# A change to a kernel

A Trainium2 kernel in Tile. Each change is traced through the code before it is run; then its result is given, and at the end why.

## The inputs

From the reference program:

~~~python
D_MODEL = 1024
BATCH = 1
SEQ = 1024
DEPTH = 1
EPS = 1e-6
POOL_WINDOWS = (2, 4, 8, 16)
N_POOL_GROUPS = len(POOL_WINDOWS)
POOL_WIDTH = D_MODEL // 2
POOL_GC = POOL_WIDTH // N_POOL_GROUPS
HEAD_DIM = 64
N_Q_HEADS = (D_MODEL // 2) // HEAD_DIM
N_KV_HEADS = 2
GROUP = N_Q_HEADS // N_KV_HEADS
ATTN_WIDTH = N_Q_HEADS * HEAD_DIM
KV_WIDTH = N_KV_HEADS * HEAD_DIM
WINDOW = 128
BLOCK = 128
NEG_INF = -1e30
ROPE_THETA = 500000.0
ROT_DIM = HEAD_DIM // 4
N_BRANCHES = 2
GATE_WIDTH = N_BRANCHES * D_MODEL
IN_SPLITS = (POOL_WIDTH, POOL_WIDTH + ATTN_WIDTH, POOL_WIDTH + ATTN_WIDTH + KV_WIDTH,
             POOL_WIDTH + ATTN_WIDTH + 2 * KV_WIDTH)
IN_WIDTH = POOL_WIDTH + ATTN_WIDTH + 2 * KV_WIDTH + GATE_WIDTH
D_FF = 4 * D_MODEL
kernel_name = "hybrid_pool_swa_sink_gated_block"
_drawn_inputs = setup_inputs
def setup_inputs(seed: int = 0) -> dict:
    key = jax.random.key(seed)
    ks = jax.random.split(key, 16)
    nrm = jax.random.normal
    f32 = jnp.float32
    def gain(k):
        return 1.0 + 0.1 * nrm(k, (DEPTH, D_MODEL), f32)
    return {
        "x": nrm(ks[0], (BATCH, SEQ, D_MODEL), f32),
        "g_mix_pre": gain(ks[1]),
        "w_in": nrm(ks[2], (DEPTH, D_MODEL, IN_WIDTH), f32) * D_MODEL ** -0.5,
        "b_in": 0.02 * nrm(ks[3], (DEPTH, IN_WIDTH), f32),
        "w_pool": nrm(ks[4], (DEPTH, N_POOL_GROUPS, POOL_GC, POOL_GC), f32) * POOL_GC ** -0.5,
        "pool_scale": 1.0 + 0.1 * nrm(ks[5], (DEPTH, POOL_WIDTH), f32),
        "attn_sinks": 0.5 * nrm(ks[6], (DEPTH, N_Q_HEADS), f32),
        "w_branch_pool": nrm(ks[7], (DEPTH, POOL_WIDTH, D_MODEL), f32) * POOL_WIDTH ** -0.5,
        "w_branch_attn": nrm(ks[8], (DEPTH, ATTN_WIDTH, D_MODEL), f32) * ATTN_WIDTH ** -0.5,
        "w_out": nrm(ks[9], (DEPTH, D_MODEL, D_MODEL), f32) * D_MODEL ** -0.5,
        "g_mix_post": gain(ks[10]),
        "g_mlp_pre": gain(ks[11]),
        "w_up": nrm(ks[12], (DEPTH, D_MODEL, D_FF), f32) * D_MODEL ** -0.5,
        "w_down": nrm(ks[13], (DEPTH, D_FF, D_MODEL), f32) * D_FF ** -0.5,
        "g_mlp_post": gain(ks[14]),
    }
def setup_inputs(seed=0):
    import zlib
    import numpy as np
    out = dict(_drawn_inputs(seed))
    spreads = {}
    factors = {'b_in': 3.3, 'attn_sinks': 8.0}
    for name, (base, spread) in spreads.items():
        noise = np.random.default_rng([zlib.crc32(name.encode()), seed]).standard_normal(out[name].shape)
        drawn = base * np.exp(spread * noise) if base else spread * noise
        out[name] = __import__('jax').numpy.asarray(drawn.astype(out[name].dtype))
    for name, factor in factors.items():
        out[name] = (out[name] * factor).astype(out[name].dtype)
    return out
~~~

## The kernel

This version passes the check below. Parts that the changes do not touch are left out, as marked.

~~~python
import numpy as np
from contextlib import ExitStack
import concourse.bass as bass
import concourse.tile as tile
from concourse import mybir
from concourse._compat import with_exitstack
F32 = mybir.dt.float32
F32R = mybir.dt.float32r
AF = mybir.ActivationFunctionType
ALU = mybir.AluOpType
AX = mybir.AxisListType
P = 128
S = 1024
D = 1024
NT = S // P
NK = D // P
# ... lines 17 to 26 left out
PASSES = ((0, 0), (0, 1), (1, 0))
# ... lines 28 to 40 left out
def block_kernel(ctx: ExitStack, tc, xt, x, consts, vecs, sinks, b_qkv, g_post, g_mlp, g_mlp_post,
# ... lines 42 to 45 left out
    bcp = ctx.enter_context(tc.tile_pool(name="bcp", bufs=2))
    st = ctx.enter_context(tc.tile_pool(name="st", bufs=3))
    wp = ctx.enter_context(tc.tile_pool(name="wp", bufs=6))
# ... lines 49 to 51 left out
    z_dram, y_dram, u_dram = (spill[i:j] for i, j in ((0, 16), (16, 20), (20, 24)))
    cnt = [0]
    def nm(s):
        cnt[0] += 1
        return f"{s}_{cnt[0]}"
    def stage(shape):
        return st.tile([P] + shape, F32, tag="st", name=nm("st"))
    def wslot(shape):
        return wp.tile([P] + shape, F32R, tag="wh", name=nm("wh"))
    yp_pool = tc.tile_pool(name="yy", bufs=4, side="right")
    yy = yp_pool.__enter__()
    ga_ = ctx.enter_context(tc.tile_pool(name="ga", bufs=6))
    ap_pool = tc.tile_pool(name="ap", bufs=1)
    ap_ = ap_pool.__enter__()
    def at(tag, bufs, shape, dt=F32):
        return ap_.tile([P] + shape, dt, tag=tag, name=nm(tag), bufs=bufs)
    def bank(tag, shape=None):
        return psum["pool"].tile([P] + (shape or [512]), F32, tag=tag, name=nm(tag), bufs=psum["bufs"][tag])
    def small(n=8, tag="sm"):
        return sp.tile([P, n], F32, tag=tag, name=nm(tag))
    def flat(t):
        return t.rearrange("p a b -> p (a b)")
    def f32(ap):
        return ap.bitcast(F32)
    def split(hi, lo, src, eng=dve, first=None):
        if first is None:
            act.copy(hi, src)
        else:
            first.tensor_copy(hi, src)
        eng.tensor_tensor(lo, src, f32(hi), ALU.subtract)
# ... lines 82 to 139 left out
    xpool = tc.tile_pool(name="xp", bufs=16, side="right", reuse_waits="tile")
    xp = xpool.__enter__()
# ... lines 142 to 144 left out
        for j, (xh, h) in enumerate(PASSES):
# ... lines 146 to 150 left out
        for j, (xh, h) in enumerate(PASSES):
# ... lines 152 to 170 left out
    for k in range(NK):
# ... lines 172 to 191 left out
        q = wslot([2, 512]) if k < 6 else ga_.tile([P, 2, 512], F32R, tag="ga", name=nm("wq"))
        if k % 2 == 0:
            wkv.append(ga_.tile([P, 2, 2, 256], F32R, tag="ga", name=nm("wkv")))
# ... lines 195 to 254 left out
    def post_qkv(n):
# ... lines 256 to 262 left out
        split(qt[:, 0, :], qt[:, 1, :], bt)
        ks = slice(n * P, (n + 1) * P)
        split(khi[:, ks], klo[:, ks], bk[:, :P])
        qts[n] = qt
        vf = at("vf", 3, [2, HD])
# ... lines 268 to 270 left out
        if n:
            dv = at("df", 1, [2, HD])
            pool.tensor_tensor(dv, vf, vfs.pop(n - 1), ALU.subtract)
# ... lines 274 to 281 left out
    def score(n, g):
# ... lines 283 to 285 left out
        if g == 0:
            scores[n] = at("s8", 3, [2, 4, P])
        s4 = scores[n][:, :, 2 * g:2 * g + 2, :]
        sb = bank("sc", [2, 2, 256])
        for i in range(2):
            m = 2 * g + i
            for j, (qx, kx) in enumerate(((0, klo), (1, khi), (0, khi))):
                for kv in range(2):
                    r = slice(kv * HD, (kv + 1) * HD)
                    pe.matmul(sb[:, kv, i, :nk], qt[r, qx, m * P:(m + 1) * P], kx[r, k0:k0 + nk],
                              start=j == 0, stop=j == 2)
        act.copy(s4, sb[:, :, :, nk - P:nk])
        prev[n, g] = s4, sb[:, :, :, :P] if n else wide(neg)
    prev, soft = {}, {}
    def score_prev(n, g):
        s4, other = prev.pop((n, g))
        dve.copy_predicated(s4, wide(from_prev), other)
# ... lines 303 to 315 left out
    def softmax_scale(n):
        s8, nmx, es, den = soft.pop(n)
# ... lines 318 to 321 left out
    def attend_t(n):
        s8 = scores.pop(n)
        pt = [at("s4", 4, [NH, P], F32R) for _ in range(2)]
# ... lines 325 to 328 left out
        split(*(flat(t) for t in pt), bs.rearrange("p a b k -> p (a b k)"))
        probs[n] = pt, None
    def attend_own(n):
        if n:
            pt = probs[n][0]
            pc = [at("s4", 4, [NH, P], F32R) for _ in range(2)]
# ... lines 335 to 338 left out
    def attend_v(n):
        pt, pc = probs.pop(n)
# ... lines 341 to 344 left out
        for j, (kv, v, p, ph) in enumerate(mms):
# ... lines 346 to 348 left out
        act.copy(flat(yt), flat(yb))
# ... lines 350 to 353 left out
    def attend_store(q, n, yt, kv, h, **how):
        q.dma_start(y_dram[:, kv * HD:(kv + 1) * HD, n * P:(n + 1) * P].rearrange("m p q -> p m q"),
                    yt[h * HD:(h + 1) * HD, kv, :].rearrange("p (m q) -> p m q", q=P), **how)
    def attend_sum(n):
        yt = halves.pop(n)
# ... lines 359 to 361 left out
    def make_rb():
        row = z_dram[0][0]
        nc.sync.dma_start(row.rearrange("(n p) -> p n", p=P), r1)
        nc.sync.dma_start(rb, row.unsqueeze(0).broadcast_to([P, S]))
    def load_w(src, shape):
        ws = stage(shape)
        nc.sync.dma_start(ws, src)
        hi, lo = wslot(shape), wslot(shape)
        split(hi, lo, ws)
        return hi, lo
    def mm_fm(bs, whi, wlo, rhs, nk):
        for k in range(nk):
            for th in range(2):
                for hl in range(2):
                    pe.matmul(bs[th], whi[:, k, :], rhs(k, hl, th), start=k == 0 and hl == 0, stop=False)
            for th in range(2):
                pe.matmul(bs[th], wlo[:, k, :], rhs(k, 0, th), start=False, stop=k == nk - 1)
    def xr(k, hl, th):
        return xs_[k][th][:, hl, :]
    OPERAND = {1: "B11", 2: "B21", 3: "B22", 4: "T4", 5: "T1", 6: "T2", 7: "T3"}
    class Pairs:
        def __init__(self, src, big, result, close_first, close0, close1, close_third):
# ... lines 384 to 387 left out
            self.X = {n: [None] * 4 for n in OPERAND.values()}
            self.raw, self.w, self.sums, self.f0, self.b1 = {}, {}, {}, {}, {}
        def load(self, f, t=None):
            t = stage([NK, P]) if t is None else t
            nc.sync.dma_start(t, self.src[f])
            self.raw[f] = t
        def operand(self, p, i):
            r0, r1_ = self.raw[2 * p], self.raw.get(2 * p + 1)
            if i in (5, 6, 3):
                if p not in self.sums:
                    self.sums[p] = ga_.tile([P, 2, 4, P], F32, tag="ga", name=nm("ws"))
                    dve.tensor_tensor(self.sums[p][:, 0], r1_[:, :4], r1_[:, 4:], ALU.add)
                src, s2 = self.sums[p][:, 0], self.sums[p][:, 1]
                if i == 6:
                    dve.tensor_tensor(s2, src, r0[:, :4], ALU.subtract)
                    src = s2
                elif i == 3:
                    src = r0[:, 4:]
                    dve.tensor_tensor(src, src, s2, ALU.subtract)
            elif i == 7:
                src = r0[:, :4]
                dve.tensor_tensor(src, r0[:, :4], r1_[:, :4], ALU.subtract)
            else:
                src = r0[:, :4] if i == 1 else r0[:, 4:] if i == 2 else r1_[:, 4:]
            t = self.big([2, 4, P]) if i in (5, 6, 7) and p else wslot([2, 4, P])
            split(t[:, 0], t[:, 1], src)
            self.w[p, i] = t[:, 0], t[:, 1]
        def both(self, p, i, j, src, tile_):
            hi, lo = tile_([2, 4, P]), tile_([2, 4, P])
            split(hi, lo, src)
            self.w[p, i], self.w[p, j] = (hi[:, 0], lo[:, 0]), (hi[:, 1], lo[:, 1])
        def sums56(self, p):
            r0, r1_ = self.raw[2 * p], self.raw[2 * p + 1]
            t = self.sums[p] = ga_.tile([P, 2, 4, P], F32, tag="ga", name=nm("ws"))
            dve.tensor_tensor(t[:, 0], r1_[:, :4], r1_[:, 4:], ALU.add)
            dve.tensor_tensor(t[:, 1], t[:, 0], r0[:, :4], ALU.subtract)
        def sums37(self, p):
            r0, r1_ = self.raw[2 * p], self.raw[2 * p + 1]
            dve.tensor_tensor(r0[:, 4:], r0[:, 4:], self.sums[p][:, 1], ALU.subtract)
            dve.tensor_tensor(r0[:, :4], r0[:, :4], r1_[:, :4], ALU.subtract)
        def split56(self, p, tile_):
            self.both(p, 5, 6, self.sums.pop(p), tile_)
        def split37(self, p, tile_):
            self.both(p, 7, 3, self.raw[2 * p].rearrange("p (a k) n -> p a k n", a=2), tile_)
        def prepare(self, p):
            self.load(2 * p)
            self.operand(p, 1)
            self.operand(p, 2)
        def mm(self, b, p, i, kts=range(4), after=False):
            w, xo = self.w[p, i], self.X[OPERAND[i]]
            for kt in kts:
                for j, (wh, xh) in enumerate(PASSES):
                    x_ = xo[kt][xh] if isinstance(xo[kt], tuple) else xo[kt][:, xh, :]
                    pe.matmul(b, w[wh][:, kt, :], x_, start=not after and kt == 0 and j == 0,
                              stop=kt == 3 and j == 2, skip_group_check=after)
        def m1(self, p, b, f=None, chain=None):
# ... lines 444 to 446 left out
            if chain is None:
                act.copy(self.f0[p][:, 512:], b)
            else:
                self.start(p, chain, b)
        def start(self, p, b, src=None):
            act.copy(b, self.f0[p][:, 512:] if src is None else src)
            self.chain[p] = b
        def m6(self, p):
            b = self.chain[p]
            self.mm(b, p, 6, after=True)
            act.copy(self.f0[p][:, 512:], b)
# ... lines 458 to 460 left out
        def m7(self, p, f1):
            b = self.chain[p]
            self.mm(b, p, 7, after=True)
            act.copy(f1[:, 512:], b)
            dve.tensor_tensor(f1[:, 512:], f1[:, 512:], self.fifth[p], ALU.add)
            self.f1[p] = f1
        def m4(self, p):
            b = self.chain.pop(p)
            self.mm(b, p, 4, after=True)
            self.close_third(2 * p + 1, self.f1.pop(p), b)
        def m3(self, p):
            f0, b = self.f0.pop(p), self.fifth.pop(p)
            u2 = f0[:, 512:]
            self.mm(b, p, 3, after=True)
            dve.tensor_tensor(u2, u2, b, ALU.add)
            self.close0(2 * p, f0)
        def m2(self, p):
            b = self.b1.pop(p)
            self.mm(b, p, 2, after=True)
            self.close_first(self.f0[p][:, :512], b)
        def rest(self, p, f1, b6, b7, b5, done=(), then=None, b4=None):
            f0 = self.f0.pop(p)
# ... lines 483 to 497 left out
            if b4 is None:
                self.mm(b7, p, 4, after=True)
# ... lines 500 to 504 left out
            self.mm(b5, p, 3, after=True)
# ... lines 506 to 509 left out
    def flush(todo):
        while todo:
            todo.pop(0)()
    def ar(shape):
        return ga_.tile([P] + shape, F32R, tag="ga", name=nm("ar"))
    def half(p, i):
        if i == 1:
            gt.f0[p] = ga_.tile([P, S], F32, tag="ga", name=nm("f0"))
        f, b = gt.f0[p], bank("mm")
        for kt in range(4):
            gt.mm(b, p, i, (kt,))
            if kt == 1:
                for th in range(2):
                    if hurry[0]:
                        due[th].append(lambda th=th: flush(between[th]))
                    else:
                        flush(between[th])
            yield 3 * 0.227
        act.copy(f[:, 512:] if i == 1 else f[:, :512], b)
        if i == 2:
            nc.sync.dma_start(f_spill(p), gt.f0.pop(p))
    def load_wb(gi):
        ws = stage([D])
        nc.sync.dma_start(ws, w_bp[gi])
        def parts():
            hi, lo = wb[gi] = wslot([D]), wslot([D])
            sc = vec[:, V_PS + gi:V_PS + gi + 1]
            act.activation(hi, ws, AF.Identity, scale=sc)
            dve.scalar_tensor_tensor(lo, ws, sc, f32(hi), ALU.mult, ALU.subtract)
        (lazy if gi > 1 else between[0]).append(parts)
    def wb_mm(gi):
        whi, wlo = wb[gi]
        t = ga_.tile([P, D], F32, tag="ga", name=nm("wt"))
        bs = [bank("mm") for _ in range(2)]
        for dj, b in enumerate(bs):
            if dj:
                yield 3 * 0.227
            for j, (ph, w) in enumerate(((0, whi), (1, whi), (0, wlo))):
                pe.matmul(b, wpts[0][:, ph, gi, :], w[:, dj * 512:(dj + 1) * 512], start=j == 0, stop=j == 2)
        for dj, b in enumerate(bs):
            act.copy(t[:, dj * 512:(dj + 1) * 512], b)
# ... lines 551 to 556 left out
    def others():
        for n in range(4, NT):
            bq[n] = bank("mm")
            for k in range(NK):
                mm_q(n, k, bq[n])
                if n == NT - 1 and k == 3:
                    flush(between[0])
                    flush(between[1])
                if k == NK - 1:
                    pre_q(n)
                yield 3 * 0.227
            if n == 5:
                gt.load(2 * spilled[0])
                between[0].append(lambda: gt.operand(spilled[0], 1))
            bkv[n] = bank("mm", [1, 256])
            for k in range(NK):
                mm_kv(n, k)
                if k == NK - 1:
# ... lines 575 to 577 left out
        gt.load(2 * spilled[1])
        steps = [(p, i) for p in spilled + (6, 7) for i in (1, 2)]
        for j, (p, i) in enumerate(steps[:16]):
            if j == 0:
                between[0].append(lambda: gt.operand(*steps[1]))
                between[0].append(lambda: gt.operand(*steps[2]))
            between[0].append(lambda j=j: gt.operand(*steps[j + 3]))
            if i == 1:
                gt.load(2 * steps[j + 4][0])
# ... lines 587 to 602 left out
            owed[0] -= c
    chains = {}
    def chain_start(gi):
        f = chains[gi][0]
        act.activation(f, f, AF.Identity, bias=vec[:, V_BU + gi:V_BU + gi + 1])
        nc.sync.dma_start(u_dram[gi], f)
        chains[gi] = f, 1
    def chain_steps(gis):
        for gi in gis:
            f, step = chains[gi]
            if gi % 2 == 0:
                t = g32([S])
            elif 2 * step < WINDOWS[gi]:
# ... lines 616 to 623 stand in the diff
        u = pool_raw[gi] = yy.tile([P, S], F32, tag="y", name=nm("d"))
        nc.sync.dma_start(u, u_dram[gi])
    def pool_diff(gi):
        w, (src, step), u = WINDOWS[gi], chains.pop(gi), pool_raw[gi]
        dve.scalar_tensor_tensor(u[:, w - 1:], src[:, w - 1:], 1.0 / w, u[:, w - 1:], ALU.mult, ALU.subtract)
        dve.tensor_tensor(src[:, :w - 1], src[:, :w - 1], cst[:, C_CNT:C_CNT + w - 1], ALU.mult)
        dve.tensor_tensor(u[:, :w - 1], src[:, :w - 1], u[:, :w - 1], ALU.subtract)
    def pool_split(gi):
        ysp[gi] = [flat(yp_tile([2, 512])) for _ in range(2)]
        split(*ysp[gi], pool_raw.pop(gi))
    def gate_first(f, b):
        act.copy(f, b)
    def gate_close(m, f):
        gate_finish(m, f)
    def gate_finish(m, f):
# ... lines 639 to 641 left out
        else:
            gate_sigmoid(m, f)
    def gate_sigmoid(m, f):
        act.activation(f, f, AF.Sigmoid, bias=vec[:, V_BG + m:V_BG + m + 1])
        nc.scalar.dma_start(z_dram[m], f)
    def gate_close_third(m, f, b):
        act.copy(f[:, :512], b)
        gate_close(m, f)
    def gate_result():
        return flat(yy.tile([P, 2, 512], F32, tag="y", name=nm("z")))
    gt = Pairs([w_g[i] for i in range(16)] + [w_u[i] for i in range(4)], ar, gate_result, gate_first, gate_close,
               gate_close, gate_close_third)
    raw_x = {}
    def load_x(kt, place):
        for k in (kt, 4 + kt):
            t = place()
            nc.sync.dma_start(t, xt[k])
            raw_x.setdefault(kt, []).append(t)
# ... lines 660 to 662 left out
    def sum_gate(kt):
        gb = vec[:, V_G + 4 + kt:V_G + 5 + kt]
        a0, a1, b0, b1 = (t[:, th * 512:(th + 1) * 512] for t in raw_x[kt] for th in range(2))
        dve.tensor_tensor(a0, a1, a0, ALU.subtract)
        dve.scalar_tensor_tensor(a1, b1, gb, a1, ALU.mult, ALU.subtract)
        dve.scalar_tensor_tensor(b1, b1, gb, a0, ALU.mult, ALU.subtract)
        dve.scalar_tensor_tensor(b0, b0, gb, b1, ALU.mult, ALU.subtract)
    def split_gate(kt, place):
        for names, src in zip((("T1", "T3"), ("T4", "T2")), raw_x.pop(kt)):
            hi, lo = place(), place()
            split(flat(hi), flat(lo), src)
            for i, n in enumerate(names):
                gt.X[n][kt] = hi[:, i, :], lo[:, i, :]
    for kt in range(4):
        for n, (k, th) in (("B11", (kt, 0)), ("B21", (4 + kt, 0)), ("B22", (4 + kt, 1))):
            gt.X[n][kt] = xs_[k][th]
    LOW, HIGH = range(4), range(4, 8)
    with tc.manual_schedule(engines={mybir.EngineType.PE, mybir.EngineType.DVE, mybir.EngineType.Activation}):
        rsqrt(r1, ssq[:, :NT], NT)
# ... lines 682 to 713 left out
        wps = stage([4, P])
        nc.sync.dma_start(wps, w_pool)
        wpt = yy.tile([P, 2, 4, P], F32R, tag="y", name="wpt")
        split(wpt[:, 0], wpt[:, 1], wps)
        wpts.append(wpt)
        fill(3.7)
        for n in range(NT):
# ... lines 721 to 723 left out
            if n + 1 < NT:
# ... lines 725 to 734 left out
            else:
                fill(4.0)
                split_gate(0, lambda: xp.tile([P, 2, 512], F32R, tag="x", name=nm("T")))
# ... lines 738 to 741 left out
            flush(due[0])
            flush(due[1])
            hurry[0] = n < NT - 3
            fill(1.2 if n < NT - 1 else 0.0)
            hurry[0] = False
            if n + 2 < NT:
                score_all(n + 2)
                score_prev(n + 2, 0)
                score_prev(n + 2, 1)
            flush(due[1])
            fill({5: 2.0, 6: 2.6, 7: 0.0}.get(n, 0.6))
            if n + 3 < NT:
                post_qkv(n + 3)
# ... lines 755 to 760 stand in the diff
                softmax_max(n + 2)
            if n:
                attend_sum(n - 1)
        gt.sums56(8)
        gt.sums37(8)
        fill(1e3)
        flush(between[0])
        flush(between[1])
        gt.operand(7, 2)
        gt.load(18)
        attend_sum(NT - 1)
    ap_pool.__exit__(None, None, None)
    psa_pool.__exit__(None, None, None)
    psum["pool"] = ctx.enter_context(tc.tile_pool(name="ps", bufs=4, space=bass.MemoryType.PSUM,
                                                reuse_waits="tile"))
    psum["bufs"] = {"at": 4, "mm": 4}
    gp_pool = tc.tile_pool(name="gp", bufs=17, reuse_waits="tile")
    gp = gp_pool.__enter__()
    def g32(shape):
        return gp.tile([P] + shape, F32, tag="g", name=nm("g"))
    def gr(shape):
        return gp.tile([P] + shape, F32R, tag="g", name=nm("gr"))
    def g_place():
        return g32([S])
    def load_f0(p):
        f = gt.f0[p] = ga_.tile([P, S], F32, tag="ga", name=nm("f0")) if 1 <= p <= 7 else g32([S])
        nc.sync.dma_start(f, f_spill(p))
        if p not in (6, 7):
            nc.gpsimd.dma_start(f[:, :512], f_spill(p)[:, 512:], accum_op=ALU.add)
    def xp_tile(shape):
        return xp.tile([P] + shape, F32R, tag="x", name=nm("wx"))
    def load_pair_of(p):
        gt.load(2 * p)
# ... lines 794 to 800 stand in the diff
        gt.split37(8, wslot)
        gt.split56(8, wslot)
        gt.m1(7, bank("mm"), ga_.tile([P, S], F32, tag="ga", name=nm("f0")))
        gt.sums56(9)
        gt.sums37(9)
        for p in (6, 7):
# ... lines 807 to 813 stand in the diff
        gt.split56(9, ar)
        held = g32([2, 512])
        b3 = {p: bank("at") for p in (8, 9)}
        gt.mm(b3[8], 8, 3)
        act.copy(held[:, 0, :], b3[8])
        gt.operand(9, 4)
        gt.mm(b3[9], 9, 3)
        act.copy(held[:, 1, :], b3[9])
        split_gate(1, lambda: gr([2, 512]))
        load_x(3, lambda: flat(yy.tile([P, 2, 512], F32, tag="y", name=nm("xr"))))
        scale_gate(2)
        act.activation(warm, r1[:, :1], AF.Sigmoid)
        late_banks = {(p, i): bank(t) for p, i, t in ((8, 6, "mm"), (8, 7, "mm"), (8, 5, "at"), (8, 4, "at"),
                                                      (9, 6, "mm"), (9, 7, "mm"), (9, 5, "at"), (9, 4, "at"))}
        load_f0(8)
        load_f0(9)
        for kt in range(4):
            for (p, i), b in late_banks.items():
# ... lines 832 to 839 left out
            if kt == 1:
                gt.sums56(0)
                gt.sums37(0)
                gt.split56(0, xp_tile)
                gt.split37(0, xp_tile)
    f1s = {}
    def early_sums(p):
        f1 = f1s[p] = gate_result()
        u2, v7 = gt.f0[p][:, 512:], f1[:, :512]
        b6, b7, b5, b4 = (late_banks[p, i] for i in (6, 7, 5, 4))
        dve.tensor_tensor(u2, u2, b6, ALU.add)
        if p == 8:
            gt.start(0, bank("mm"))
        dve.tensor_tensor(v7, u2, b7, ALU.add)
        dve.tensor_tensor(f1[:, 512:], v7, b5, ALU.add)
        dve.tensor_tensor(u2, u2, b5, ALU.add)
        dve.tensor_tensor(v7, v7, b4, ALU.add)
    def early_third(p):
# ... lines 858 to 876 stand in the diff
              mybir.EngineType.Pool}
    V, U = slice(512, 1024), slice(0, 512)
    with tc.manual_schedule(engines=MANUAL):
        load_f0(1)
        load_pair_of(1)
        early_sums(8)
        gt.sums56(1)
        gt.sums37(1)
        gt.mm(gt.chain[0], 0, 6, after=True)
        act.copy(gt.f0[0][:, V], gt.chain[0])
        gt.split56(1, xp_tile)
        gt.m5(0, bank("at"))
        early_sums(9)
        gt.operand(0, 4)
        gt.start(1, bank("mm"))
        gt.mm(gt.chain[0], 0, 7, after=True)
        gt.split37(1, wslot)
        gate_finish(17, f1s.pop(8))
        for p in range(1, 7):
            load_f0(p + 1)
            load_pair_of(p + 1)
            if p == 5:
                for o in ORDER:
                    attn_load(*o)
            chain_steps(STEPS.get(p, ()))
            b, c, e = gt.chain[p - 1], gt.chain[p], gt.fifth.pop(p - 1)
            f0, f1 = gt.f0.pop(p - 1), gate_result()
            act.copy(f1[:, V], b)
            dve.tensor_tensor(f1[:, V], f1[:, V], e, ALU.add)
            gt.mm(c, p, 6, after=True)
            gt.sums56(p + 1)
            gt.sums37(p + 1)
            act.copy(gt.f0[p][:, V], c)
            if p in STARTS:
                chain_start(STARTS[p])
            gt.split56(p + 1, xp_tile if p < 6 else ar)
            gt.mm(b, p - 1, 4, after=True)
            act.copy(f1[:, U], b)
            dve.tensor_tensor(f1, f1, rb, ALU.mult)
            gt.operand(p, 4)
            gt.mm(e, p - 1, 3, after=True)
            if p < 6:
                gt.start(p + 1, bank("mm"))
            dve.tensor_tensor(f0[:, V], f0[:, V], e, ALU.add)
            gate_sigmoid(2 * p - 1, f1)
            dve.tensor_tensor(f0, f0, rb, ALU.mult)
            gt.split37(p + 1, wslot)
            gate_sigmoid(2 * p - 2, f0)
            gt.m5(p, bank("at"))
            gt.mm(c, p, 7, after=True)
            if p == 1:
# ... lines 928 to 966 stand in the diff
        gate_sigmoid(13, f1)
# ... lines 968 to 1017 stand in the diff
    gm = snk
    def parts(hi, lo):
        return hi, lo
    def flip(dst, src):
        act.activation(dst, src, AF.Identity, scale=-1.0)
    def split_half(tile_, src):
        t = tile_([2, 512])
        split(t[:, 0, :], t[:, 1, :], src)
        return t[:, 0, :], t[:, 1, :]
    def merged(m):
        zp = zm[m]
        first, second = zp[:, :512], zp[:, 512:]
        if m < 4:
            if m % 2 == 0:
                s3raw.append(ga_.tile([P, 2, 512], F32, tag="ga", name=nm("s3")))
            Am["A11"][m] = split_half(gr, first)
            dve.tensor_tensor(s3raw[m // 2][:, m % 2, :], first, second, ALU.subtract)
        else:
            k = m - 4
            s2, s1 = zm[k][:, :512], zm[k][:, 512:]
            Am["A12"][k] = split_half(ar, first)
            dve.tensor_tensor(s1, second, s1, ALU.subtract)
            dve.tensor_tensor(s2, s2, s1, ALU.add)
    def sum4(k):
        first = zm[4 + k][:, :512]
        dve.tensor_tensor(first, zm[k][:, :512], first, ALU.subtract)
    def wo_rows(c, h, j):
        return w_o[4 * h + 2 * c:4 * h + 2 * c + 2].rearrange("k p n -> p k n")[:, :, 512 * j:512 * j + 512]
    def wo_split(name, c, src, tile_):
        hi, lo = tile_(name + "h"), tile_(name + "l")
        split(hi, lo, flat(src))
        Wm.setdefault(name, [None] * 4)
        for i in range(2):
            Wm[name][2 * c + i] = hi[:, i * 512:(i + 1) * 512], lo[:, i * 512:(i + 1) * 512]
    def wo_raw(name, c, tile_):
        h, j = {"B11": (0, 0), "B12": (0, 1), "B21": (1, 0), "B22": (1, 1)}[name]
        t = tile_([2, 512])
        nc.sync.dma_start(t, wo_rows(c, h, j))
        return t
    def wo_add(t, name, c):
        h, j = {"B11": (0, 0), "B12": (0, 1), "B21": (1, 0), "B22": (1, 1)}[name]
        nc.gpsimd.dma_start(t, wo_rows(c, h, j), accum_op=ALU.add)
    def wo_early(name):
        return yy.tile([P, D], F32R, tag="y", name=nm(name))
    def wraw(shape):
        return wp.tile([P] + shape, F32, tag="wh", name=nm("qr"))
    nc.sync.dma_start(gm, g_mlp.rearrange("(k p) -> p k", p=P))
    gate_of, wraw_of, w_of, bs_of = {}, {}, {}, {}
    def bp_load(m):
        wraw_of[m] = stage([4, P])
        nc.sync.dma_start(wraw_of[m], wbp_dram[m])
    def bp_split(m):
        w_of[m] = wslot([4, P]), wslot([4, P])
        split(*w_of[m], wraw_of.pop(m))
    def bp_mul(m):
        zp = gate_of.pop(m)
        for th in range(2):
            sl = slice(th * 512, (th + 1) * 512)
            dve.tensor_tensor(zp[:, sl], zp[:, sl], bs_of[m][th], ALU.mult)
        dve.tensor_tensor(zp, zp, za[m], ALU.add)
# ... lines 1078 to 1086 stand in the diff
        bp_load(1)
        for m in range(8):
            if m < 7:
                gate_of[m + 1] = gate_load(m + 1)
            if m < 6:
# ... lines 1092 to 1105 stand in the diff
                wo_split("B11", m - 5, b11[m - 5], wo_early)
    xpool.__exit__(None, None, None)
    xqpool = tc.tile_pool(name="xq", bufs=4, side="right", reuse_waits="tile")
    xq = xqpool.__enter__()
    opool = tc.tile_pool(name="wo", bufs=12, side="right", reuse_waits="tile")
    wo = opool.__enter__()
    def wo_tile(name):
        return wo.tile([P, D], F32R, tag="wo", name=nm(name))
    gpost_b = bcast(g_post, D)
    junk_b = bcp.tile([P, D], F32, tag="bc", name="junk_b")
    b21 = [wo_raw("B21", c, stage) for c in range(2)]
    def mean_sq(src_halves, junk_halves):
        a = small(2, "sq")
# ... lines 1119 to 1127 left out
    hs = [None] * NT
    ct, sq2 = [None] * NT, [None] * NT
    def wo_mm(bs, a, w, after=False):
        for t in range(4):
            for k in range(4):
                for j, (ah, wh) in enumerate(PASSES):
                    pe.matmul(bs[t], Am[a][k][ah][:, t * P:(t + 1) * P], Wm[w][k][wh],
                              start=not after and k == 0 and j == 0, stop=k == 3 and j == 2, skip_group_check=after)
            yield t
    osq = sp.tile([P, 2, NT], F32, tag="osq", name="osq", bufs=1)
    nsq = sp.tile([P, NT], F32, tag="nsq", name="nsq", bufs=1)
    orr = sp.tile([P, NT], F32, tag="orr", name="orr", bufs=1)
    ort = sp.tile([P, 7, NT], F32, tag="ort", name="ort", bufs=1)
# ... lines 1141 to 1156 left out
    def load_res(n):
        xres[n] = g32([D])
# ... lines 1159 to 1161 left out
    def out_add(n):
        dve.scalar_tensor_tensor(ct[n], xres.pop(n), r1[:, n:n + 1], ct[n], ALU.mult, ALU.add)
# ... lines 1164 to 1166 left out
    def tr_block(th, k):
        b = bank("at", [4, P])
        for i in range(4):
            pe.transpose(b[:, i, :], hs[4 * th + i][:, k * P:(k + 1) * P], ident)
        return flat(b)
    def build_first(kt, h):
        if h == 0:
            raw[kt] = g32([2, 512])
# ... lines 1175 to 1179 left out
        dve.scalar_tensor_tensor(t[:, 1, :], b, g, f32(t[:, 0, :]), ALU.mult, ALU.subtract)
        X["B21" if h else "B11"][kt] = t
    def tr_second(kt):
        return tr_block(1, kt), tr_block(1, 4 + kt)
    def build_second(kt, b12, b22):
        tmp = ga_.tile([P, 2, 512], F32, tag="ga", name=nm("tt"))
        r11, r21 = raw[kt][:, 0, :], raw[kt][:, 1, :]
        t3, t2 = tmp[:, 0, :], tmp[:, 1, :]
        g1, g2 = gm[:, kt:kt + 1], gm[:, 4 + kt:5 + kt]
        act.activation(t3, b12, AF.Identity, scale=g1)
        dve.scalar_tensor_tensor(r11, b12, g1, r11, ALU.mult, ALU.subtract)
        dve.scalar_tensor_tensor(t2, b22, g2, r11, ALU.mult, ALU.subtract)
        dve.scalar_tensor_tensor(t3, b22, g2, t3, ALU.mult, ALU.subtract)
        t = ar([2, 512])
        act.activation(t[:, 0, :], b22, AF.Identity, scale=g2)
        dve.scalar_tensor_tensor(t[:, 1, :], b22, g2, f32(t[:, 0, :]), ALU.mult, ALU.subtract)
        X["B22"][kt] = t
        both_splits("T3", "T2", kt, tmp)
        dve.tensor_tensor(r21, r21, t2, ALU.subtract)
    def both_splits(n1, n2, kt, src):
        hi, lo = (yy.tile([P, 2, 512], F32R, tag="y", name=nm(n1)) if kt == 0 else
                  fp.tile([P, 2, 512], F32R, tag="T", name=nm(n1)) for _ in range(2))
        split(flat(hi), flat(lo), flat(src))
        for i, n in enumerate((n1, n2)):
            X[n][kt] = hi[:, i, :], lo[:, i, :]
    def build_last(kt):
        both_splits("T1", "T4", kt, raw[kt])
# ... lines 1207 to 1209 left out
    def up_close0(m, f):
        act.activation(f[:, 512:], f[:, 512:], AF.Relu)
        act.activation(f, f, AF.Square)
        def store():
            g = f_odd.pop(m + 1)
            t = g32([2, 512])
            s4 = (g32([S]) if m < 2 * NF0 else bcp.tile([P, S], F32, tag="bc", name=nm("s4")))[:, :512]
            dve.tensor_tensor(t[:, 0, :], f[:, 512:], g[:, 512:], ALU.add)
            dve.tensor_tensor(t[:, 1, :], t[:, 0, :], f[:, :512], ALU.subtract)
            dve.tensor_tensor(f[:, 512:], f[:, :512], f[:, 512:], ALU.subtract)
            dve.tensor_tensor(s4, g[:, :512], t[:, 1, :], ALU.subtract)
# ... lines 1221 to 1224 left out
            q.dma_start(fd[:, 6, :], s4)
        stores.append(store)
    stores = []
    def flush():
        while stores:
            stores.pop()()
# ... lines 1231 to 1241 left out
    def up_big(shape):
        return xq.tile([P] + shape, F32R, tag="x1", name=nm("wx"))
    up = Pairs(w_up, up_big, lambda: g32([S]), up_close_first, up_close0, up_close1, up_close_third)
    X = up.X
    with tc.manual_schedule(engines=MANUAL):
        bp_mul(7)
        bm = [bank("mm") for _ in range(4)]
        merged(7)
        q3 = [wo_raw("B12", c, wraw) for c in range(2)]
        for c in range(2):
            wo_add(q3[c], "B22", c)
        for t in wo_mm(bm, "A11", "B11"):
            if t == 0:
                wo_split("B21", 0, b21[0], wo_tile)
            elif t == 1:
                wo_split("B21", 1, b21[1], wo_tile)
            else:
                wo_split("Q1", t - 2, q1[t - 2], wo_tile)
                wo_add(q1[t - 2], "B22", t - 2)
            ct[4 + t] = xq.tile([P, D], F32, tag="x1", name=nm("c2"))
            act.copy(ct[4 + t][:, :512], bm[t])
        flip(gpost_b[:, 512:], gpost_b[:, 512:])
        def s12(k):
            hi, lo = gr([D]), gr([D])
            split(hi, lo, zm[k])
            Am["S2"][k] = hi[:, :512], lo[:, :512]
            Am["S1"][k] = hi[:, 512:], lo[:, 512:]
        b22 = [wo_raw("B22", c, stage) for c in range(2)]
        for k in range(4):
            s12(k)
        up.load(0)
        for t in wo_mm(bm, "A12", "B21", True):
            ct[t] = yy.tile([P, D], F32, tag="y", name=nm("c1"))
            act.copy(ct[t][:, :512], bm[t])
            sum4(t)
        for c in range(2):
            wo_split("B22", c, b22[c], wo_tile)
        ba = [bank("at") for _ in range(4)]
        for t in wo_mm(ba, "S1", "Q1"):
            act.copy(ct[4 + t][:, 512:], ba[t])
            Am["A22"][t] = split_half(ar, zm[4 + t][:, 512:])
            if t < 2:
                wo_split("Q2", t, q1[t], wo_tile)
                wo_add(q1[t], "B21", t)
# ... lines 1286 to 1290 left out
        up.load(2)
        bm = [bank("mm") for _ in range(4)]
        for t in wo_mm(bm, "S2", "Q2"):
            u = ct[4 + t]
            dve.tensor_tensor(u[:, :512], u[:, :512], bm[t], ALU.subtract)
# ... lines 1296 to 1300 left out
    p01, p23, p45, p67 = slice(0, 2), slice(2, 4), slice(4, 6), slice(6, 8)
    CORE = {mybir.EngineType.PE, mybir.EngineType.DVE, mybir.EngineType.Activation}
    with tc.manual_schedule(engines={mybir.EngineType.PE}):
        for n in range(4):
            load_res(n)
        for t in wo_mm(ba, "S4", "B22", True):
            dve.tensor_tensor(ct[t][:, 512:], ct[4 + t][:, :512], ba[t], ALU.add)
            out_sq(t, 1)
            if t < 2:
                wo_split("Q4", t, q1[t], wo_tile)
# ... lines 1311 to 1321 left out
        up.load(4)
        bm = [bank("mm") for _ in range(4)]
# ... lines 1324 to 1359 left out
    B_OF = {"B11": (0, 0), "B12": (0, 1), "B21": (1, 0), "B22": (1, 1)}
# ... lines 1361 to 1369 left out
    def m1_late(p):
        up.m1(p, bank("mm"), bcp.tile([P, S], F32, tag="bc", name=nm("f0")) if p < 6 else None)
# ... lines 1372 to 1374 left out
    with tc.manual_schedule(engines={mybir.EngineType.PE}):
# ... lines 1376 to 1381 left out
        up.load(6)
        up.load(8)
        up.load(10)
# ... lines 1385 to 1394 left out
        up.load(0)
        up.load(1)
        up.load(12)
# ... lines 1398 to 1415 left out
        for kt in range(4):
# ... lines 1417 to 1424 left out
        for kt in range(1, 4):
            first_kt(kt)
    def load_pair(p):
        up.load(2 * p)
        up.load(2 * p + 1, g32([NK, P]))
    load_pair(1)
    up.rest(0, ga_.tile([P, S], F32, tag="ga", name="f1_first"), b6, b7, bank("at"), done=(6, 7),
            b4=bank("mm"))
    for p in range(1, NP):
# ... lines 1434 to 1437 left out
        if p == NP - 1:
            for s_, (ft, wt) in ((0, (stage([2, 512]), stage([2, 512]))), (1, (stage([2, 512]), g32([2, 512]))),
                                 (2, (g32([2, 512]), g32([2, 512])))):
                nc.sync.dma_start(ft, f_block(A_OF[1], s_))
                nc.sync.dma_start(wt, w_block("B11", s_))
                early_raw[s_] = ft, wt
            fo = wslot([2, 512]), wslot([2, 512])
            split(*fo, early_raw[0][0])
            wo_ = gr([2, 512]), gr([2, 512])
            split(*wo_, early_raw[0][1])
# ... lines 1448 to 1450 left out
        if last:
            up.m1(p, bank("at"))
# ... lines 1453 to 1455 left out
        else:
            up.m1(p, bank("at"), chain=bank("mm"))
# ... lines 1458 to 1514 left out
                dve.tensor_tensor(wt, res["B12", s_], wt, ALU.subtract)
# ... lines 1516 to 1522 left out
                dve.tensor_tensor(wt, res["B22", s_], wt, ALU.subtract)
            elif i == 7:
                wt = res["B12", s_]
                dve.tensor_tensor(wt, res["B22", s_], wt, ALU.subtract)
            else:
                wt = streamed("B21", s_)
                dve.tensor_tensor(wt, wt, res["B11", s_], ALU.subtract)
# ... lines 1530 to 1537 left out
    def down_mm(i, s_, bs, after, order, last=(NS - 1, 1)):
        for s2, k2, t in order:
# ... lines 1540 to 1545 left out
        squared.append(act.activation(junk, v, AF.Square, scale=ROOT_D, accum_out=sq[:, dj, n:n + 1]))
# ... lines 1547 to 1578 left out
    def last_tile(i, n, b, order):
# ... lines 1580 to 1603 left out
        xo = flat(xf[n])
# ... lines 1605 to 1731 left out
def kernel(**inputs):
# ... lines 1733 to 1736 left out
    for name, arr in _layout(inputs):
        arrays[f"in_{name}_dram"] = np.ascontiguousarray(arr)
        args.append(nc.dram_tensor(f"in_{name}_dram", arr.shape, F32, kind="ExternalInput").ap())
    x1 = nc.dram_tensor("x1_dram", (NT, P, D), F32, kind="Internal").ap()
    spill = nc.dram_tensor("spill_dram", (24, P, S), F32, kind="Internal").ap()
# ... lines 1742 to 1748 left out
~~~

## The check

Each version is built for the chip and then run in the instruction-level simulator with its race detector on. The run must end, and the outputs must be finite and agree with the reference within bounds. A version can fail by a data race, a semaphore race, a deadlock, NaN or inf, wrong values, a read of memory that it has not written, or a refusal by the build. The simulator fills memory that was never written with NaN and refuses most reads of bytes that still belong to an earlier tile. Tile gives a tile its slot at its first write; tiles of one tag take their slots in the order in which the code first writes them, while other ready work may be reordered; a deadlock over slots is found when the kernel is built.

## Change 1, to the kernel above

~~~diff
--- before.py
+++ after.py
@@ -616,8 +616,8 @@
                 t = ga_.tile([P, S], F32, tag="ga", name=nm("t"))
             else:
                 t = gate_result()
-            dve.tensor_tensor(t[:, step:], f[:, step:], f[:, :S - step], ALU.add)
-            dve.tensor_copy(t[:, :step], f[:, :step])
+            pool.tensor_tensor(t[:, step:], f[:, step:], f[:, :S - step], ALU.add)
+            pool.tensor_copy(t[:, :step], f[:, :step])
             chains[gi] = t, 2 * step
     pool_raw = {}
     def pool_load(gi):
@@ -755,6 +755,8 @@
             if n == 4:
                 load_x(0, lambda: at("qkv", 3, [S]))
                 gt.load(16, at("qkv", 3, [NK, P]))
+            if n == NT - 1:
+                gt.load(19, ga_.tile([P, NK, P], F32, tag="ga", name=nm("r19")))
             if n == 6:
                 gt.load(17, yy.tile([P, NK, P], F32, tag="y", name="r17"))
             if n + 2 < NT:
@@ -794,7 +796,6 @@
         gt.load(2 * p + 1, xp.tile([P, NK, P], F32, tag="x", name=nm("r1")) if p < 6 and p % 2 == 0 else g32([NK, P]))
     with tc.manual_schedule(engines={mybir.EngineType.PE, mybir.EngineType.DVE, mybir.EngineType.Activation,
                                      mybir.EngineType.SP}):
-        gt.load(19, g32([NK, P]))
         load_x(1, lambda: flat(yy.tile([P, 2, 512], F32, tag="y", name=nm("xr"))))
         load_x(2, g_place)
         gt.m1(6, bank("mm"), ga_.tile([P, S], F32, tag="ga", name=nm("f0")))
@@ -807,7 +808,7 @@
             gt.m2(p)
             nc.sync.dma_start(f_spill(p), gt.f0.pop(p))
             if p == 6:
-                gt.split37(9, ar)
+                gt.split37(9, xp_tile)
                 scale_gate(1)
         gt.operand(8, 4)
         sum_gate(1)
@@ -858,19 +859,19 @@
         f0 = gt.f0[p]
         dve.tensor_tensor(f0[:, 512:], f0[:, 512:], held[:, p - 8, :], ALU.add)
         gate_close(2 * p, gt.f0.pop(p))
-    asp = [[None, None], [None, None]]
-    attn_raw = {}
+    attn_raw, attn = {}, {}
     def attn_load(th, kh):
-        t = attn_raw[th, kh] = xp.tile([P, 2, 512], F32R, tag="x", name=nm("yalo"))
-        nc.sync.dma_start(f32(t), y_dram[2 * kh:2 * kh + 2, :, th * 512:(th + 1) * 512].rearrange("m p q -> p m q"))
-    def attn_hi(th, kh):
-        hi, lo = xp.tile([P, 2, 512], F32R, tag="x", name=nm("yahi")), attn_raw[th, kh]
-        act.copy(hi, f32(lo))
-        asp[th][kh] = (hi, lo)
-    def attn_lo(th, kh):
-        hi, lo = asp[th][kh]
-        dve.tensor_tensor(lo, f32(lo), f32(hi), ALU.subtract)
-    ORDER = ((0, 0), (1, 0), (0, 1), (1, 1))
+        t = attn_raw[th, kh] = xp.tile([P, 2, 512], F32, tag="x", name=nm("ya"))
+        nc.sync.dma_start(t, y_dram[2 * kh:2 * kh + 2, :, th * 512:(th + 1) * 512].rearrange("m p q -> p m q"))
+    def attn_block(name, o, tile_):
+        attn[name] = hi, lo = tile_([2, 512]), tile_([2, 512])
+        split(flat(hi), flat(lo), flat(attn_raw[o]))
+    def attn_sum(dst, a, b):
+        d, a, b = (flat(attn_raw[o]) for o in (dst, a, b))
+        pool.tensor_tensor(d, a, b, ALU.subtract)
+    ORDER = ((0, 0), (1, 0), (1, 1), (0, 1))
+    def yp_tile(shape):
+        return xp.tile([P] + shape, F32R, tag="x", name=nm("yp"))
     STARTS, STEPS = {1: 1, 2: 3, 3: 0, 4: 2}, {3: (1, 1), 4: (0, 3), 5: (3, 3, 3), 6: (2, 2)}
     ysp = {}
     MANUAL = {mybir.EngineType.PE, mybir.EngineType.DVE, mybir.EngineType.Activation,
@@ -928,39 +929,102 @@
                 gate_finish(19, f1s.pop(9))
             if p in (2, 3):
                 early_third(p + 6)
+            if p == 6:
+                attn_block("B11", (0, 0), yp_tile)
+                attn_sum((0, 0), (1, 0), (0, 0))
+                attn_sum((1, 0), (1, 1), (1, 0))
     def gate_load(m):
         t = g32([S])
         nc.sync.dma_start(t, z_dram[m])
         return t
-    def yp_tile(shape):
-        return xp.tile([P] + shape, F32R, tag="x", name=nm("yp"))
-    za, ba_raw, ba_gate, ba_w, ba_bs = [], {}, {}, {}, {}
-    def ba_load(m):
-        ba_gate[m] = gate_load(8 + m)
-        ba_raw[m] = stage([4, P])
-        nc.sync.dma_start(ba_raw[m], w_ba[m])
-    def ba_split(m):
-        ba_w[m] = wslot([4, P]), wslot([4, P])
-        split(*ba_w[m], ba_raw.pop(m))
-    def ba_mul(m):
-        z = ba_gate.pop(m)
-        for th, b in enumerate(ba_bs.pop(m)):
-            sl = slice(th * 512, (th + 1) * 512)
-            dve.tensor_tensor(z[:, sl], z[:, sl], b, ALU.mult)
-        za.append(z)
+    za, ba_raw, ba_sums, ba_w, ba_z = [], {}, {}, {}, {}
+    ba_first, ba_chain, ba_fifth, ba_f = {}, {}, {}, {}
+    def ba_load(p):
+        t = ba_raw[p] = stage([NK, P])
+        nc.sync.dma_start(t[:, :4], w_ba[2 * p])
+        for i in range(2):
+            nc.sync.dma_start(t[:, 4 + 2 * i:6 + 2 * i], w_ba[2 * p + 1][:, 2 - 2 * i:4 - 2 * i])
+    def ba_gates(p):
+        ba_z[p] = gate_load(8 + 2 * p), gate_load(9 + 2 * p)
+        za.extend(ba_z[p])
+    def ba_sum(p):
+        t, q = ba_raw[p], stage([NK, P])
+        a11, a12, a22, a21 = (t[:, 2 * i:2 * i + 2] for i in range(4))
+        s1, s2, s3, s4 = (q[:, 2 * i:2 * i + 2] for i in range(4))
+        pool.tensor_tensor(s1, a21, a22, ALU.add)
+        pool.tensor_tensor(s2, s1, a11, ALU.subtract)
+        pool.tensor_tensor(s3, a12, s2, ALU.subtract)
+        pool.tensor_tensor(s4, a11, a21, ALU.subtract)
+        ba_sums[p] = q
+    def ba_put(p, items, hi, lo):
+        for j, i in enumerate(items):
+            ba_w[p, i] = tuple(t[:, 2 * j:2 * j + 2] for t in (hi, lo))
+    def ba_split(p):
+        for a, b, items in ((0, 4, (1, 2)), (4, 6, (4,))):
+            t = wslot([2, b - a, P])
+            split(flat(t[:, 0]), flat(t[:, 1]), flat(ba_raw[p][:, a:b]))
+            ba_put(p, items, t[:, 0], t[:, 1])
+    def ba_sums_hi(p):
+        hi = wslot([NK, P])
+        act.copy(flat(hi), flat(ba_sums[p]))
+        ba_sums[p] = ba_sums[p], hi
+    def ba_sums_lo(p):
+        q, hi = ba_sums.pop(p)
+        lo = wslot([NK, P])
+        dve.tensor_tensor(flat(lo), flat(q), flat(f32(hi)), ALU.subtract)
+        ba_put(p, (5, 6, 3, 7), hi, lo)
+    def ba_mm(b, p, i, after=False):
+        w, xo = ba_w.pop((p, i)), attn[OPERAND[i]]
+        for kt in range(2):
+            for j, (wh, xh) in enumerate(PASSES):
+                pe.matmul(b, w[wh][:, kt, :], xo[xh][:, kt, :], start=not after and kt == 0 and j == 0,
+                          stop=kt == 1 and j == 2, skip_group_check=after)
+    def ba_m1(p):
+        ba_first[p], ba_chain[p] = bank("at"), bank("mm")
+        ba_mm(ba_first[p], p, 1)
+        act.copy(ba_chain[p], ba_first[p])
+    def ba_m2(p):
+        b, z = ba_first.pop(p), ba_z[p][0]
+        ba_mm(b, p, 2, after=True)
+        dve.tensor_tensor(z[:, U], z[:, U], b, ALU.mult)
+    def ba_m6(p):
+        ba_f[p] = ga_.tile([P, S], F32, tag="ga", name=nm("fv"))
+        ba_mm(ba_chain[p], p, 6, after=True)
+        act.copy(ba_f[p][:, U], ba_chain[p])
+    def ba_m5(p):
+        ba_fifth[p] = bank("at")
+        ba_mm(ba_fifth[p], p, 5)
+    def ba_m7(p):
+        f, z = ba_f[p][:, V], ba_z[p][1]
+        ba_mm(ba_chain[p], p, 7, after=True)
+        act.copy(f, ba_chain[p])
+        dve.tensor_tensor(f, f, ba_fifth[p], ALU.add)
+        dve.tensor_tensor(z[:, V], z[:, V], f, ALU.mult)
+    def ba_m4(p):
+        b, z = ba_chain.pop(p), ba_z[p][1]
+        ba_mm(b, p, 4, after=True)
+        dve.tensor_tensor(z[:, U], z[:, U], b, ALU.mult)
+    def ba_m3(p):
+        b, z, f = ba_fifth.pop(p), ba_z[p][0], ba_f.pop(p)[:, U]
+        ba_mm(b, p, 3, after=True)
+        dve.tensor_tensor(f, f, b, ALU.add)
+        dve.tensor_tensor(z[:, V], z[:, V], f, ALU.mult)
     with tc.manual_schedule(engines=MANUAL):
         c, e, f0 = gt.chain.pop(6), gt.fifth.pop(6), gt.f0.pop(6)
         f1, g0, g1 = gate_result(), gt.f0.pop(7), gate_result()
         u2, b6 = g0[:, V], bank("at")
         gt.mm(b6, 7, 6)
         chain_steps((2,))
+        ba_load(0)
+        ba_load(1)
+        ba_sum(0)
         act.copy(f1[:, V], c)
         dve.tensor_tensor(f1[:, V], f1[:, V], e, ALU.add)
         gt.operand(7, 4)
         gt.mm(c, 6, 4, after=True)
         dve.tensor_tensor(u2, u2, b6, ALU.add)
-        attn_hi(*ORDER[0])
-        attn_lo(*ORDER[0])
+        attn_block("B22", (1, 1), ar)
+        attn_sum((1, 1), (1, 1), (0, 0))
         act.copy(f1[:, U], c)
         gt.mm(e, 6, 3, after=True)
         dve.tensor_tensor(f1, f1, rb, ALU.mult)
@@ -968,50 +1032,66 @@
         b7, b5 = bank("mm"), bank("at")
         gt.mm(b7, 7, 7)
         dve.tensor_tensor(f0[:, V], f0[:, V], e, ALU.add)
-        ba_load(0)
-        ba_load(1)
-        ba_split(0)
-        attn_hi(*ORDER[1])
+        ba_gates(0)
+        attn_block("B21", (0, 1), yp_tile)
+        attn_sum((0, 1), (0, 1), (1, 1))
         dve.tensor_tensor(f0, f0, rb, ALU.mult)
         gate_sigmoid(12, f0)
-        attn_hi(*ORDER[2])
+        ba_split(0)
         gt.mm(b5, 7, 5)
         dve.tensor_tensor(g1[:, V], u2, b7, ALU.add)
-        attn_lo(*ORDER[1])
+        ba_sums_hi(0)
+        ba_sums_lo(0)
         gt.mm(b7, 7, 4, after=True)
         dve.tensor_tensor(g1[:, V], g1[:, V], b5, ALU.add)
-        attn_lo(*ORDER[2])
-        attn_hi(*ORDER[3])
-        ba_split(1)
-        attn_lo(*ORDER[3])
+        attn_block("T1", (0, 0), yp_tile)
         gt.mm(b5, 7, 3, after=True)
         dve.tensor_tensor(g1[:, U], u2, b7, ALU.add)
+        attn_block("T2", (1, 1), yp_tile)
         dve.tensor_tensor(g1, g1, rb, ALU.mult)
-        gate_sigmoid(15, g1)
-        ba_load(2)
         POOLS = (1, 0, 3, 2)
-        pool_load(POOLS[0])
-        pool_load(POOLS[1])
-        for m in range(8):
-            if m < 5:
-                ba_load(m + 3)
-            ba_bs[m] = bank("mm"), bank("mm")
-            mm_fm(ba_bs[m], *ba_w[m], lambda k, hl, th: asp[th][k // 2][hl][:, k % 2, :], 4)
-            if m:
-                ba_mul(m - 1)
-            else:
+        for p in range(4):
+            if p < 3:
+                ba_gates(p + 1)
+                ba_sum(p + 1)
+            if p < 2:
+                ba_load(p + 2)
+            ba_m1(p)
+            if p:
+                ba_m4(p - 1)
+                ba_sums_lo(p)
+            ba_m2(p)
+            if p:
+                ba_m3(p - 1)
+            if p == 0:
+                gate_sigmoid(15, g1)
                 dve.tensor_tensor(u2, u2, b5, ALU.add)
                 dve.tensor_tensor(g0, g0, rb, ALU.mult)
-            if m < 6:
-                ba_split(m + 2)
-            if m == 0:
+                attn_block("T3", (1, 0), yp_tile)
+            if p < 2:
+                pool_load(POOLS[2 * p])
+                pool_load(POOLS[2 * p + 1])
+            ba_m6(p)
+            if p == 0:
                 gate_sigmoid(14, g0)
-            if 1 < m < 6:
-                pool_split(POOLS[m - 2])
-            if 0 < m < 5:
-                pool_diff(POOLS[m - 1])
-            if 0 < m < 3:
-                pool_load(POOLS[m + 1])
+            if p < 3:
+                ba_split(p + 1)
+            ba_m5(p)
+            ba_m7(p)
+            if p == 0:
+                attn_block("T4", (0, 1), yp_tile)
+            if p < 3:
+                ba_sums_hi(p + 1)
+            if p == 0:
+                pool_diff(POOLS[0])
+            if p in (1, 2):
+                pool_split(POOLS[p - 1])
+                pool_diff(POOLS[p])
+            if p == 2:
+                pool_diff(POOLS[3])
+            if p == 3:
+                pool_split(POOLS[2])
+                pool_split(POOLS[3])
     zm, s3raw = [], []
     Am = {n: [None] * 4 for n in ("A11", "A12", "A22", "S1", "S2", "S3", "S4")}
     Wm = {}
@@ -1078,9 +1158,6 @@
         zm.append(zp)
     b11 = {}
     with tc.manual_schedule(engines=MANUAL):
-        q1 = [wo_raw("B11", c, wraw) for c in range(2)]
-        for c in range(2):
-            wo_add(q1[c], "B12", c)
         bp_load(0)
         gate_of[0] = gate_load(0)
         bp_split(0)
@@ -1092,14 +1169,19 @@
                 bp_load(m + 2)
             bs_of[m] = bank("mm"), bank("mm")
             mm_fm(bs_of[m], *w_of[m], lambda k, hl, th: ysp[k][hl][:, th * 512:(th + 1) * 512], 4)
-            if m:
+            if m == 0:
+                ba_m4(3)
+                ba_m3(3)
+            else:
                 bp_mul(m - 1)
-            else:
-                ba_mul(7)
             if m < 7:
                 bp_split(m + 1)
             if m:
                 merged(m - 1)
+            if m == 1:
+                q1 = [wo_raw("B11", c, wraw) for c in range(2)]
+                for c in range(2):
+                    wo_add(q1[c], "B12", c)
             if m in (4, 5):
                 b11[m - 4] = wo_raw("B11", m - 4, stage)
             if m in (5, 6):
~~~

### Trace

1. The diff, hunk by hunk.
   - `chain_steps`: add and copy move from `dve` to `pool`.
   - `gt.load(19)` moves from a `g32` tile to a `ga` tile at `n == NT - 1`.
   - `split37(9)` moves from `ar` (tag `ga`) to `xp_tile` (tag `x`).
   - Attention operands: four raw `x` tiles, `attn_block` pairs, `attn_sum` on Pool in place; `yp_tile` is defined earlier.
   - The `w_ba` product becomes seven products per pair `p`: `ba_*` functions on tags `st`, `wh`, `ga`, `g`, banks `at` and `mm`.
   - Its last two products (`ba_m4(3)`, `ba_m3(3)`) move into the next block at `m == 0`; `q1` moves to `m == 1`.

2. `chain_steps` on Pool. Are the operands legal? `f` starts as the tile stored by `nc.sync.dma_start(u_dram[gi], f)`, and `t` is an SBUF tile, so Pool touches no PSUM. Each Q7 core works on its own 16 partitions of both operands, so consecutive steps stay within a core, and Tile adds the waits. `t` and `f` are distinct tiles, so the shifted read does not overlap the write. At p=5 the three steps of gi=3 need `ga`: f0_4, f0_5, f0_6, the old step, t, t = 6. The old step is released after the first new one, so `ws` for pair 6 gets a slot. Closed.

3. `r19` in `ga`. After the change `ga` holds r19, f0_6, f0_7 and ws9 at `sums56(9)`; `split56(9, ar)` adds two, making at most six. r19's last read is `gt.operand(9, 4)`, right after. The generator's use of `ga` near n=7 is partly in omitted lines; the printed tiles there are f0 and `wt`, both short-lived.

4. `split37(9, xp_tile)`. Slots of `x`: 16. Live for the gate product: B22 (4) and T of kt 0 (4). B11 (4) ends with `m1(7)`, B21 (4) with `m2(7)`. At p=6 two of B11's slots serve. Later, pair 0 takes four and a raw tile one. Could omitted `split_gate` lines use more `x`? The passing loop at p=5 already needs 4 raw + 2 + 2 = 8 besides the 8 live, so no long-lived tile is hidden there.

5. Algebra of the operands. `sum_gate` gives T1=B12-B11, T3=B22-B12, T2=B22-T1, T4=B21-T2. With key (th, kh): B11=(0,0), B12=(1,0), B21=(0,1), B22=(1,1). `attn_sum((0,0),(1,0),(0,0))` is T1; `((1,0),(1,1),(1,0))` T3; `((1,1),(1,1),(0,0))` T2; `((0,1),(0,1),(1,1))` T4. Each overwrite comes after the split that reads the raw block: B11, B22 and B21 are split before their sums. In code order T3's read of (1,1) comes before T2's overwrite, and Tile adds the wait, so T3 reads (1,1) before T2 overwrites it.

6. Algebra of the weights. `ba_load` puts A11, A12 in 0:4; i=0 gives 4:6 = A22, i=1 gives 6:8 = A21, matching the unpacking `a11, a12, a22, a21`. The sums are S1, S2=S1-A11, A12-S2, A11-A21, put as `(5, 6, 3, 7)`, the same as `sums56` and `sums37`. Results: M1+M2 to z0[U]; M1+M6 to f[U]; +M7 in the chain, plus M5 to z1[V]; +M4 to z1[U]; f[U]+M5+M3 to z0[V]. All four quadrants match. `za` is extended in order 0..7.

7. PSUM. `act.copy(ba_chain[p], ba_first[p])` seeds a bank, then `after=True` matmuls add. The Trainium skill's PSUM page says ACT writes do not set `has_written`, and a matmul adds where an earlier matmul left the bit set. The four `mm` banks were written in full by the late banks (8,6), (8,7), (9,6), (9,7), so every bit is set. Counts: `at` holds e, b6, b5, first, fifth; `mm` holds c, b7, chain(p), chain(p+1); at most 4 of each at once. DVE instructions read one PSUM input each.

8. `wh`, six slots. At `ba_sums_lo(0)` six are live: the pair-7 split37 hi and lo, operand (7,4), two from `ba_split(0)`, and the sums' hi. Does the seventh tile deadlock? The split37 pair lives to `gt.mm(b5, 7, 3)`, which must follow DVE's read of b5, itself after `ba_sums_lo(0)`: a cycle if slots rotated. But the old code kept `q1` in `wh` through eight `bp_split` pairs, which a fixed rotation could not allow; slots go to whatever is free. Operand (7,4) is released by `gt.mm(b7, 7, 4, after=True)`, whose DVE needs, the read of b7 the last of them, all come before `ba_sums_lo(0)`. PE gets there alone. Closed narrowly.

9. `wh` in the loop. p=0: `split(1)` fills five and six; `sums_hi(1)` takes the tile of items 1, 2 (after `m2(0)`). p=1: `sums_lo(1)` follows `ba_m4(0)`, freeing item 4; `split(2)` follows `m3(0)`, freeing hi and lo. p=2, 3 repeat. Next block: three left of pair 3 plus two of `bp_split(0)` = 5; `bp_split(1)` follows `ba_m3(3)`. At m=1, w1, w2 and `q1` are 6, and w0 is finished.

10. `st`, three slots: raw0, raw1, q0; q1 takes raw0's after `split(0)`; raw2 takes q0's; q2 takes raw1's; raw3 waits for `sums_lo(1)`, which needs only p=0 work; q3 takes raw2's after `split(2)`. No cycle.

11. `x` in the last block: 8 gate + 4 raw + B11 2 + B21 2 = 16. T1 needs T's kt 0 tiles, done after `mm(b7,7,7)`, `mm(b5,7,5)`, `mm(b7,7,4)`, all earlier on PE. T2: 16 at most. T3 and T4 follow `mm(b5,7,3)`. Then 12 for attention; pool splits make 14, 16; the last two at p=3 follow m1, m2, m6, m5 of pair 3, which release B11, B21, T2, T1.

12. `ga`: B22 at its split: f0_6, f0_7, pair-7 split56 (2), B22 (2) = 6, exact. `fv(p)` ends at `m3(p)`, before `m6(p+1)`. `y`: chains 1 and 3, u1, u0; the third load takes chain 1's slot after `pool_diff`, the fourth waits for `pool_split` at p=1, which needs no later load. Gates 14, 15 are stored at p=0 and loaded at p=2.

13. Operand order: T2 before `m6(0)`, T1 before `m5(0)`, T3 before `m7(0)`, T4 before `m4(0)`. Nothing is read before its writer. The riskiest access is lo of `ba_sums_lo(0)`, closed by `gt.mm(b7, 7, 4, after=True)`. The forecast is a pass, with slot pressure in omitted lines as the remaining doubt.

Verdict before the run: it passes the check (chance of passing: 77 in 100).

### Result

The version passed the check.

## Why change 1 passed

A near version deadlocked:

~~~text
DeadlockException: Deadlock detected!
Tile st_579_3563 (needed by I-3564, InstDMACopy from kernel.py::1144) is waiting for a slot of tag 'st' of pool 'st' (bufs=3); all of that tag's slots are held by st_567_3502, st_571_3510, st_573_3514.
Tile wh_569_3506 (needed by I-3508, InstTensorCopy from kernel.py::78) is waiting for a slot of tag 'wh' of pool 'wp' (bufs=6); all of that tag's slots are held by qr_565_3496, qr_566_3498, wh_550_3395, wh_551_3396, wh_553_3415, wh_554_3416.
If the tiles on a line above must be live at the same time, raise bufs= for their tag or give some of them another tag.
  line 1822, in kernel: with tile.TileContext(nc) as tc:
~~~

From that version to this one (the hunks that bear on the fault; 5 others are left out):

~~~diff
--- before.py
+++ after.py
@@ -966,10 +961,16 @@
             ba_w[p, i] = tuple(t[:, 2 * j:2 * j + 2] for t in (hi, lo))
     def ba_split(p):
-        hi, lo = wslot([6, P]), wslot([6, P])
-        split(flat(hi), flat(lo), flat(ba_raw[p][:, :6]))
-        ba_put(p, (1, 2, 4), hi, lo)
-    def ba_split_sums(p):
-        hi, lo = wslot([NK, P]), wslot([NK, P])
-        split(flat(hi), flat(lo), flat(ba_sums.pop(p)))
+        for a, b, items in ((0, 4, (1, 2)), (4, 6, (4,))):
+            t = wslot([2, b - a, P])
+            split(flat(t[:, 0]), flat(t[:, 1]), flat(ba_raw[p][:, a:b]))
+            ba_put(p, items, t[:, 0], t[:, 1])
+    def ba_sums_hi(p):
+        hi = wslot([NK, P])
+        act.copy(flat(hi), flat(ba_sums[p]))
+        ba_sums[p] = ba_sums[p], hi
+    def ba_sums_lo(p):
+        q, hi = ba_sums.pop(p)
+        lo = wslot([NK, P])
+        dve.tensor_tensor(flat(lo), flat(q), flat(f32(hi)), ALU.subtract)
         ba_put(p, (5, 6, 3, 7), hi, lo)
     def ba_mm(b, p, i, after=False):
@@ -1155,7 +1159,4 @@
     b11 = {}
     with tc.manual_schedule(engines=MANUAL):
-        q1 = [wo_raw("B11", c, wraw) for c in range(2)]
-        for c in range(2):
-            wo_add(q1[c], "B12", c)
         bp_load(0)
         gate_of[0] = gate_load(0)
@@ -1178,4 +1179,8 @@
             if m:
                 merged(m - 1)
+            if m == 1:
+                q1 = [wo_raw("B11", c, wraw) for c in range(2)]
+                for c in range(2):
+                    wo_add(q1[c], "B12", c)
             if m in (4, 5):
                 b11[m - 4] = wo_raw("B11", m - 4, stage)
~~~

The place that decides is tag `wh`, six slots, where the `w_ba` block meets the next one. `ba_m4(3)` and `ba_m3(3)` stand behind `mm_fm(bs_of[m], *w_of[m], ...)` at `m == 0`, and PE follows code order there, so pair 3's weights stay live until `bp_split(0)` has its two tiles.

In the near version `q1` came first. Its `wh` slots are all named: `qr_565`, `qr_566`, and `wh_550`, `wh_551`, `wh_553`, `wh_554`, which counting the `nm` calls makes pair 3's two weight pairs. By the same count `wh_569` is the hi tile of `bp_split(0)`. PE could not pass `mm_fm` without it, and only the matmuls behind `mm_fm` free pair 3; `q1` lives on past `wo_split("Q1", ...)`, to `wo_split("Q4", ...)`. The `st` line follows: `st_567`, the raw tile, waits for that split.

Here `if m == 1:` loads `q1` after pair 3, and `ba_split` gives item 4 its own tile, so three remain and 3 + 2 = 5. Moving `q1` is the essential part: 3 + 2 of `q1` + 2 is 7. The near version with only `q1` moved is not run.

The rule comes from the message (all six held) and the code's order. The kernel before the change also loaded `q1` first, but all its `w_ba` matmuls were already issued.

On a chip. No chip run of this version is shown, and a pass in the simulator leaves that open.

The trace in hindsight. Step 9 decided it: "three left of pair 3 plus two of `bp_split(0)` = 5", then `w1`, `w2` and `q1`.

Step 2, "the three steps of gi=3 need `ga`": two do; the last has 2·8 = 16, not below 16, and takes `gate_result()`. The six still hold.
Step 3, "the printed tiles there are f0 and `wt`": `gt.sums56(8)` just after the loop also takes `ga`.
Step 10, "needs only p=0 work": `ba_sums_lo(1)` needs `ba_m4(0)`, which PE issues in trip p=1 behind `ba_m1(1)`. No cycle follows.

Steps 3 and 4 rested partly on left-out lines; step 8's free-slot rule was inferred. The pass settles these slot doubts at build.

To carry over. When matmuls are moved behind the next block's first matmul, count every slot of the weight tag that they still hold, plus any long-lived tile loaded before them, against what that first matmul needs.
